# A change to a kernel

A Trainium2 kernel in raw Bass. Each change is traced through the code before it is run; then its result is given, and at the end why.

## The inputs

From the reference program:

~~~python
D_MODEL = 1024
BATCH = 1
SEQ = 256
DEPTH = 2
CHUNK = 64
D_MIX = D_MODEL
POOL_WINDOWS = (2, 4, 8, 16)
N_POOL_GROUPS = len(POOL_WINDOWS)
D_POOL = D_MIX // 4
POOL_GC = D_POOL // N_POOL_GROUPS
D_SGU = D_MIX // 2
SGU_HEADS = 4
SGU_HD = D_SGU // SGU_HEADS
SGU_BLOCK = 128
D_CONV = D_MIX - D_POOL - D_SGU
CONV_W = 3
D_IN = D_POOL + 2 * D_SGU + 3 * D_CONV
SPLITS = (D_POOL, D_POOL + D_SGU, D_POOL + 2 * D_SGU, D_POOL + 2 * D_SGU + D_CONV, D_POOL + 2 * D_SGU + 2 * D_CONV)
D_FF = (7 * D_MODEL) // 2
N_EXPERTS = 8
TOP_K = 2
N_DENSE = (DEPTH + 1) // 2
N_MOE = DEPTH // 2
EPS = 1e-6
Q_BLOCK = 128
D_MIX_2 = D_MODEL
N_HEADS = 8
QK_NOPE = 64
QK_ROPE = 32
QK_DIM = QK_NOPE + QK_ROPE
V_DIM = 64
Q_LORA = 384
KV_LORA = 256
ATTN_W = N_HEADS * V_DIM
CONV_W_2 = D_MIX_2 - ATTN_W
CONV_K = 31
D_FF_2 = 2816
ROPE_THETA = 10000.0
IN_COLS = Q_LORA + KV_LORA + QK_ROPE + 2 * CONV_W_2
_drawn_inputs = setup_inputs
def setup_inputs(seed=0):
    out = dict(first_inputs(seed))
    for name, value in second_inputs(seed + 1).items():
        if name != "x":
            out[name + "_2"] = value
    return out
def setup_inputs(seed=0):
    import zlib
    import numpy as np
    out = dict(_drawn_inputs(seed))
    spreads = {}
    factors = {'sgu_ln_b': 2.846,
     'router_b': 3.614,
     'ffn1_norm_2': 4.349,
     'mix_norm_2': 4.208,
     'q_latent_norm_2': 8.0,
     'kv_latent_norm_2': 8.0,
     'q_norm_2': 8.0,
     'k_norm_2': 8.0,
     'conv_ln_g_2': 4.111,
     'conv_ln_b_2': 4.411,
     'ffn2_norm_2': 5.109}
    for name, (base, spread) in spreads.items():
        noise = np.random.default_rng([zlib.crc32(name.encode()), seed]).standard_normal(out[name].shape)
        drawn = base * np.exp(spread * noise) if base else spread * noise
        out[name] = __import__('jax').numpy.asarray(drawn.astype(out[name].dtype))
    for name, factor in factors.items():
        out[name] = (out[name] * factor).astype(out[name].dtype)
    return out
~~~

## The kernel

This version passes the check below. Parts that the changes do not touch are left out, as marked.

~~~python
from contextlib import ExitStack
import numpy as np
import concourse.bass as bass
from concourse import mybir
F32 = mybir.dt.float32
F32R = mybir.dt.float32r
I32 = mybir.dt.int32
ACT = mybir.ActivationFunctionType
ALU = mybir.AluOpType
AX = mybir.AxisListType.X
P = 128
T = 256
TT = T // P
D = 1024
KD = D // P
F1 = 3584
F2 = 2816
FW = 256
NE = 8
PIECE = KD * FW
RING = 6
HRING = 3
EPS = 1e-6
DP, DS, DC = 256, 512, 256
WINDOWS = (2, 4, 8, 16)
PAD = 16
SH = 4
CW = 3
NH, QK, NOPE, ROPE, VD = 8, 96, 64, 32, 64
# ... lines 30 to 33 left out
NEG = -1e30
SCALE = float(QK) ** -0.5
THETA = 10000.0
STEPS1 = F1 // FW
# ... lines 38 to 44 stand in the diff
MIX2_SIZES = (KD * FW,) * 6 + (KD * 160, 2 * D, 2 * NH * QK, NH * QK) + (2 * D,) * 4
MIX2_WHOLE = range(4, 10)
def rope_tables():
    pos = np.arange(T, dtype=np.float32)
# ... lines 49 to 54 left out
    def stage(kind, layer, pieces, steps=0, **more):
        stages.append(dict(kind=kind, layer=layer, Q=len(stages), **at, **more))
# ... lines 57 to 74 left out
def build(nc, A, rope, out):
    stages = plan()
    with ExitStack() as ctx:
        def sb(name, shape, dt=F32):
            return ctx.enter_context(nc.sbuf_tensor(name, shape, dt))
# ... lines 80 to 85 left out
        xn = sb("xn", [P, TT, D])
        xhl = sb("xhl", [P, KD, 2 * T], F32R)
        xh, xl = xhl[:, :, 0:T], xhl[:, :, T:2 * T]
# ... lines 89 to 94 left out
        ident = sb("ident", [P, P])
# ... lines 96 to 98 left out
        before = sb("before", [P, P])
# ... lines 100 to 109 left out
        gains = sb("gains", [P, D])
        lng = sb("lng", [P, DS])
        lnb = sb("lnb", [P, DS])
        psc = sb("psc", [P, DP])
        poolw = sb("poolw", [P, 2, 2, P])
        wsT = sb("wsT", [P, 2, SH, P])
        qkg = sb("qkg", [P, 2, 2, QK])
        routw = sb("routw", [P, KD, NE])
# ... lines 118 to 127 stand in the diff
        hstd = sb("hstd", [P, 2, TT, NH])
        hrstd = sb("hrstd", [P, 2, TT, NH])
        nmax = sb("nmax", [P, TT * NH])
        psum_p = sb("psum_p", [P, TT * NH])
# ... lines 132 to 162 left out
        s1 = Scratch()
# ... lines 164 to 166 left out
        w8 = s1("w8", [P, 2, PAD + T])
        w16 = s1("w16", [P, 2, PAD + T])
        dT = s1("dT", [P, 2, T])
        gcT = s1("gcT", [P, 2, T])
        zpad = s1("zpad", [P, 2, CW - 1 + T])
        zc = s1("zc", [P, 2, T])
        gb = s1("gb", [P, TT, DC])
# ... lines 174 to 179 stand in the diff
        yh = s2("yh", [P, D], F32R)
        yl = s2("yl", [P, D], F32R)
        pick = s2("pick", [P, TT, P], F32R)
        pickT = s2("pickT", [P, T], F32R)
        s3 = Scratch()
        qk = s3("qk", [P, TT, 2 * NH, QK])
        xT = nc.alloc_sbuf_tensor_at("xT", [P, KD, T], F32, offset=base)
# ... lines 187 to 200 left out
        sums = s3("sums", [P, 2, TT, NH])
# ... lines 202 to 208 left out
        banks = ctx.enter_context(nc.psum_tensor("banks", [P, 8, 512], F32))
        bank = [banks[:, i, :] for i in range(8)]
# ... lines 211 to 214 left out
        R_BANK = 5
        class Ring:
            def __init__(self, tag):
# ... lines 218 to 220 left out
                self.multiplied = sem(f"{tag}multiplied")
# ... lines 222 to 236 left out
        main = Ring("")
# ... lines 238 to 248 left out
        rbc_done = sem("rbc_done")
# ... lines 250 to 262 left out
        def ev(name):
            if name not in E:
                E[name] = sem(name)
            return E[name]
# ... lines 267 to 289 left out
        real = [st for st in stages if st["kind"] != "post"]
# ... lines 291 to 295 left out
        for st in real:
# ... lines 297 to 309 left out
        def col(name, i, n=1):
            tile, at = where[name]
            return chan[:, tile, at + i:at + i + n]
        def after(st):
            return next((n for n in stages[st["Q"] + 1:] if n["kind"] != "post"), None)
        def weights_of(st):
            l = st["layer"]
            if st["kind"] == "ffn1":
                return A["ffn_w_gate"], A["ffn_w_up"], A["ffn_w_down"]
# ... lines 319 to 328 stand in the diff
            return b[:, :].rearrange("p (s t) -> p s t", s=2)
        def both(b):
            return banks[:, b:b + 2, 0:T]
        def rbc_over(n):
# ... lines 333 to 336 left out
        def sp_load(sp, S, c, i, src, n):
            if not isinstance(i, int) or c >= RING:
                sp.wait_ge(S.multiplied, c - RING + 1 + 6 * i)
# ... lines 340 to 351 left out
        def sp_ffn(sp, S, st, wg, wu, wd, e=0):
# ... lines 353 to 400 left out
        def act_hi(act, S, c, i, n=PIECE):
            act.wait_ge(S.raw_full[c % RING], 16 * (c // RING + 1 + i))
            if not isinstance(i, int) or c >= HRING:
                act.wait_ge(S.multiplied, split_back(S, c, HRING) + 1 + 6 * i)
            nc.scalar.copy(hi[:, hslot(S, c), 0:n], raw[:, c % RING, 0:n]).then_inc(S.hi_done, 1)
# ... lines 406 to 466 left out
        def act_norm(act, st):
            M, post = st["M"], post_before(st)
            nc.scalar.preload_act_table(ACT.Sqrt)
            for k in range(KD):
                act.wait_ge(turned, 4 * M + k // 2 + 1)
                nc.scalar.activation(xh[:, k, :], bank[TURN[k // 2]][:, k % 2 * T:(k % 2 + 1) * T], ACT.Copy,
                                     scale=col(("gain", M), k)).then_inc(xh_done, 1)
            for t in range(TT):
# ... lines 475 to 478 left out
                nc.scalar.activation(junk[:, t, :], x[:, t, :], ACT.Square,
                                     accum_out=ssq[:, t:t + 1]).then_inc(ssq_done, 1)
            if post:
                for t in range(TT):
                    act.wait_ge(ev("xg_done"), TT * post["layer"] + t + 1)
                    act.wait_ge(ssq_done, TT * M + t + 1)
                    nc.scalar.activation(junk[:, t, :], xn[:, t, :], ACT.Square,
                                         accum_out=ssq[:, 2 + t:3 + t]).then_inc(ev("post_ssq"), 1)
# ... lines 487 to 490 left out
        def act_last_norm(act):
            nc.scalar.preload_act_table(ACT.Sqrt)
            for t in range(TT):
                act.wait_ge(x_done, 4 * len(real))
                nc.scalar.activation(junk[:, t, :], x[:, t, :], ACT.Square,
                                     accum_out=ssq[:, t:t + 1]).then_inc(ssq_done, 1)
            act.wait_ge(var_done, len(real) + 1)
            nc.scalar.activation(std[:, 0:2], var[:, 0:2], ACT.Sqrt).then_inc(std_done, 1)
# ... lines 499 to 506 left out
        def act_experts(act, S, st):
# ... lines 508 to 514 left out
            def expert(e, last):
# ... lines 516 to 533 left out
                act.wait_ge(S.multiplied, B + 3 * n + 6 * i0)
                for b in range(2):
                    nc.scalar.copy(yh[:, 512 * b:512 * b + 512], bank[2 + b][:, :]).then_inc(S.yh_done, 1)
                if not last:
# ... lines 538 to 540 left out
                    act_hi(act, S, gate_at(B, 1) + 1, i1)
                    act_hi(act, S, rows_at(B, 0), i1)
                    act_round_h(act, S, rows_at(B, -1), i1, S0 + n, st["S"])
            with act.Fori(0, NE - 1) as e:
                expert(e, False)
            expert(NE - 1, True)
        def act_mix1(act, st):
# ... lines 548 to 580 stand in the diff
            nc.scalar.preload_act_table(ACT.Sigmoid)
            act_hi(act, main, B + 2, 0)
            act.wait_ge(xl_done, 8 * (st["M"] + 1))
            for k in range(KD):
                nc.scalar.activation(xT[:, k, :], bank[TURN[k // 2]][:, k % 2 * T:(k % 2 + 1) * T], ACT.Copy,
                                     scale=col(("gain", st["M"]), k)).then_inc(ev("xT_done"), 1)
            for c in range(4):
# ... lines 588 to 590 left out
                nc.scalar.activation(acc[:, c, :], upad[:, c, 0:T], ACT.Identity, scale=col(("cw2", l), c),
                                     bias=col(("cb", l), c)).then_inc(ev("gate_act"), 1)
                if c == 0:
                    act_hi(act, main, B + 3, 0)
            def latent(c, b, half, gain):
                nc.scalar.activation(latT[:, c, :], bank[b][:, half * T:half * T + T], ACT.Copy,
                                     scale=gain).then_inc(ev("lat_out"), 1)
            def squared(c, b, half):
                nc.scalar.activation(latsq[:, c, :], bank[b][:, half * T:half * T + T],
                                     ACT.Square).then_inc(ev("lat_out"), 1)
            act.wait_ge(main.multiplied, B + 5)
# ... lines 602 to 605 left out
            act.wait_ge(main.multiplied, B + 6)
# ... lines 607 to 611 left out
            act.wait_ge(main.multiplied, B + 7)
# ... lines 613 to 617 left out
            def head_squares(b, d, g, t, h):
                for i in range(4):
                    ins = nc.scalar.activation(junk[:, 0, 128 * i:128 * i + d], bank[b][:, i * (P if g else QK):
                                               i * (P if g else QK) + d], ACT.Square,
                                               accum_out=sums[:, g, t, 4 * h + i:4 * h + i + 1])
                ins.then_inc(ev("head_sq"), 1)
            for n, (h, t) in enumerate(HALVES):
                if n < 3:
                    act.wait_ge(ev("qkv_mm"), 6 * l + n + 1)
                else:
                    act.wait_ge(main.multiplied, B + 8)
# ... lines 629 to 631 left out
                if n == 1:
                    act.wait_ge(ev("mix2_var"), 4 * l + 1)
                    nc.scalar.activation(std[:, 2:6], var[:, 2:6], ACT.Sqrt).then_inc(ev("mix2_std"), 1)
            act.wait_ge(ev("mix2_var"), 4 * l + 2)
            nc.scalar.activation(hstd[:, 1], hvar[:, 1], ACT.Sqrt).then_inc(ev("mix2_std"), 1)
# ... lines 637 to 661 left out
            for i in range(NH + 1):
                if i < NH:
# ... lines 664 to 667 left out
                    for t in range(TT):
                        c0, c1 = (0, P) if t == 0 else (P, 3 * P)
                        nc.scalar.activation(prob[:, h % 2, c0:c1], bank[h % 2][:, c0:c1], ACT.Exp,
                                             bias=negm[:, 2 * h + t:2 * h + t + 1], scale=prq[:, t, h:h + 1],
                                             accum_out=psum_p[:, t * NH + h:t * NH + h + 1]).then_inc(ev("exp_out"), 1)
# ... lines 673 to 686 left out
            for b in range(2):
                act.wait_ge(ev("cat_turned"), 4 * l + 3 + b)
                for i in range(2):
                    c = 2 * b + i
                    nc.scalar.activation(acc[:, c, :], bank[b][:, i * T:i * T + T], ACT.Silu,
                                         scale=col(("clg", l), c), bias=col(("clb", l), c)).then_inc(achain, 1)
# ... lines 693 to 779 left out
        def pe_last_rows(pe, st, c, ah, al):
            pe.wait_ge(main.lo_done, split_no(main, c) + 1)
            r, hr = c % RING, hslot(main, c)
            nxt = after(st)
            for n, (h, t) in enumerate(((0, 0), (0, 1), (1, 0), (1, 1))):
                if n == 3 and nxt:
                    pe_turn_x(pe, nxt["M"], 0)
                tk = slice(t * P, t * P + P)
                for s in range(2):
                    wgt = slice(s * D + h * 512, s * D + h * 512 + 512)
                    for a, w in ((ah, hi[:, hr]), (ah, lo[:, r]), (al, hi[:, hr])):
                        mm = pe.matmul(bank[DOWN[2 * t + h]][:, :], a[:, s, tk], w[:, wgt], start=False,
                                       stop=(s == 1 and a is al), skip_group_check=True)
                mm.then_inc(down_part if n < 3 else main.multiplied, 1)
            if nxt:
                pe_turn_x(pe, nxt["M"], 1)
        def pe_turn_r(pe, st):
            n = sum(s["kind"] != "moe" for s in real[:st["M"]])
            pe.wait_ge(rb_done, n + 1)
            for t in range(TT):
                mm = pe.transpose(bank[R_BANK][:, t * P:t * P + P], rb[:, t, :], ident[:, :])
            mm.then_inc(rb_turned, 1)
        def pe_rows(pe, S, c, i, ah, al, nt, first=False, last=False):
            pe.wait_ge(S.lo_done, split_no(S, c) + 1 + 6 * i)
            r, hr = c % RING, hslot(S, c)
            for s in range(2):
                for t in range(nt):
                    tk = slice(t * P, t * P + P)
                    for h in range(2):
                        o = bank[DOWN[2 * t + h]][:, :]
                        wgt = slice(s * D + h * 512, s * D + h * 512 + 512)
                        pe.matmul(o, ah[:, s, tk], hi[:, hr, wgt], start=(first and s == 0), stop=False,
                                  skip_group_check=True)
                        pe.matmul(o, ah[:, s, tk], lo[:, r, wgt], start=False, stop=False, skip_group_check=True)
                    for h in range(2):
                        o = bank[DOWN[2 * t + h]][:, :]
                        wgt = slice(s * D + h * 512, s * D + h * 512 + 512)
                        mm = pe.matmul(o, al[:, s, tk], hi[:, hr, wgt], start=False, stop=(last and s == 1),
                                       skip_group_check=True)
            return mm.then_inc(S.multiplied, 1)
# ... lines 820 to 879 left out
        def pe_turn(pe, src, banks, chunks, signal):
            for k in chunks:
                for t in range(TT):
                    o = bank[banks[k // 2]][:, k % 2 * T + t * P:k % 2 * T + t * P + P]
                    mm = pe.transpose(o, src[:, t, k * P:k * P + P], ident[:, :])
                if k % 2 or k == chunks[-1]:
                    mm.then_inc(signal, 1)
# ... lines 887 to 955 left out
            with pe.Fori(0, NE - 1) as e:
                expert(e, False)
            expert(NE - 1, True)
        def pe_mix1(pe, st):
# ... lines 960 to 1000 stand in the diff
            for k in range(KD):
                mm = pe.matmul(out, raw[:, c % RING, k * row + a0:k * row + a0 + n], xT[:, k, :], start=(k == 0),
                               stop=(k == KD - 1))
            return mm
        def pe_mix2(pe, st):
            B, l = st["B"], st["layer"]
            for m in range(4):
                if m == 2:
                    pe.wait_ge(ev("xT_done"), 8 * (l + 1))
                pe_cols(pe, main, B + m, 0, m, T).then_inc(main.multiplied, 1)
                if m == 0:
                    pe_turn_r(pe, st)
            for m, b in ((4, 4), (5, 6)):
# ... lines 1014 to 1016 left out
                mm.then_inc(main.multiplied, 1)
            pe_raw_wait(pe, B + 6)
            pe_whole_cols(pe, B + 6, 160, 0, P, bank[7][:, 0:T])
            pe_whole_cols(pe, B + 6, 160, P, ROPE, bank[7][0:ROPE, T:2 * T]).then_inc(main.multiplied, 1)
# ... lines 1021 to 1024 left out
            for n, (h, t) in enumerate(HALVES):
# ... lines 1026 to 1028 left out
                mm.then_inc(ev("qkv_mm") if n < 3 else main.multiplied, 1)
# ... lines 1030 to 1045 left out
            for n, (h, t) in enumerate(HALVES):
                for k in range(3):
# ... lines 1048 to 1050 left out
                    if n == 3 and k >= 1:
                        mm.then_inc(main.multiplied, 1)
# ... lines 1053 to 1181 left out
        def _(pool):
            g = nc.gpsimd
            n = 0
            def link(ins):
                nonlocal n
                n += 1
                ins.then_inc(pchain, 1)
                pool.wait_ge(pchain, n)
# ... lines 1190 to 1218 left out
            assert len(small) == N_SMALL
            for dst, src in small:
                pool.dma_start(dst, src).then_inc(ev("small_in"), 16)
            for r in range(2):
# ... lines 1223 to 1229 stand in the diff
            pool.wait_ge(ev("moe_xn"), TT)
            load_gain(1)
            for g in range(2):
                pool.wait_ge(ev("xg_done"), TT * (g + 1))
                load_gain(2 + g)
        @block.vector
        def _(dve):
            v = nc.vector
            count = [0]
            def note(ins):
                count[0] += 1
                ins.then_inc(chain, 1)
            def settle():
                dve.wait_ge(chain, count[0])
            def link(ins):
                note(ins)
                settle()
# ... lines 1247 to 1250 left out
            def lo_piece(S, c, i, n=PIECE):
                dve.wait_ge(S.hi_done, split_no(S, c) + 1 + 6 * i)
                v.tensor_tensor(lo[:, c % RING, 0:n], raw[:, c % RING, 0:n], hi[:, hslot(S, c), 0:n].bitcast(F32),
                                ALU.subtract).then_inc(S.lo_done, 1)
            def hidden(S, c, i, t):
                dve.wait_ge(S.sg_done, t + 1)
                dve.wait_ge(S.multiplied, c + 1 + 6 * i)
                dve.wait_ge(S.hl_done, t)
                v.tensor_tensor(hf[:, 0, :], sg[:, 0, :], bank[UP][:, 0:FW], ALU.mult).then_inc(S.hf_done, 1)
            def rest_h(S, t):
                dve.wait_ge(S.hh_done, t + 1)
                v.tensor_tensor(hl[:, :, 0:P], turned_h(), hh[:, :, 0:P].bitcast(F32),
                                ALU.subtract).then_inc(S.hl_done, 1)
# ... lines 1264 to 1272 left out
            def ffn(st):
                B, n, S0, F0 = st["B"], st["n"], st["S"], st["F"]
                def gate(j):
                    dve.wait_ge(part_done, 2 * F0 + 2 * j + 1)
                    v.tensor_tensor(gsum[:, :, :], both(GATE2), part[:, :, :], ALU.add).then_inc(gsum_made, 1)
                    dve.wait_ge(gsum_made, F0 + j + 1)
                    v.tensor_tensor(gsum[:, :, :], gsum[:, :, :], rbc_over(2), ALU.mult).then_inc(gsum_done, 1)
                def scale(j):
# ... lines 1281 to 1319 left out
            def join(st, factor, end):
                nxt = after(st)
                for n, (h, t) in enumerate(((0, 0), (0, 1), (1, 0), (1, 1))):
# ... lines 1323 to 1329 left out
                    v.scalar_tensor_tensor(xs, bank[DOWN[2 * t + h]][:, :], factor, xs, ALU.mult,
                                           ALU.add).then_inc(x_done, 1)
# ... lines 1332 to 1334 left out
            def norm(st):
                M, post = st["M"], post_before(st)
                if post:
                    dve.wait_ge(gain_in, 16 * (post["layer"] + 2))
                    dve.wait_ge(x_done, 4 * M)
                    for t in range(TT):
                        v.tensor_tensor(xn[:, t, :], x[:, t, :], gains[:, :], ALU.mult).then_inc(ev("xg_done"), 1)
                dve.wait_ge(ssq_done, TT * M + TT)
                if post:
                    v.tensor_scalar(var[:, 2:4], ssq[:, 0:2], 1.0 / D, EPS, ALU.mult, ALU.add).then_inc(ev("post_var"), 1)
# ... lines 1345 to 1349 left out
                    v.tensor_scalar(var[:, 0:2], rstd[:, 4:6], 1.0 / D, EPS, ALU.mult, ALU.add).then_inc(var_done, 1)
                else:
                    v.tensor_scalar(var[:, 0:2], ssq[:, 0:2], 1.0 / D, EPS, ALU.mult, ALU.add).then_inc(var_done, 1)
# ... lines 1353 to 1362 left out
                for t in range(TT):
                    ins = v.tensor_scalar(rb[:, t, :], ones[:, :], rstd[:, t:t + 1], None, ALU.mult)
                ins.then_inc(rb_done, 1)
# ... lines 1366 to 1370 left out
                v.tensor_copy(rbc[:, :], bank[R_BANK][:, 0:T]).then_inc(rbc_done, 1)
                dve.wait_ge(rbc_done, n + 1)
            def last_norm():
                M = len(real)
                dve.wait_ge(ssq_done, TT * M + TT)
                v.tensor_scalar(var[:, 0:2], ssq[:, 0:2], 1.0 / D, EPS, ALU.mult, ALU.add).then_inc(var_done, 1)
# ... lines 1377 to 1379 left out
                for t in range(TT):
                    v.scalar_tensor_tensor(x[:, t, :], x[:, t, :], rstd[:, t:t + 1], gains[:, :], ALU.mult,
                                           ALU.mult).then_inc(ev("out_ready"), 1)
            def turned_rest(dst, src, gain, high, signal):
                v.scalar_tensor_tensor(dst, src, gain, high.bitcast(F32), ALU.mult, ALU.subtract).then_inc(signal, 1)
            def mix1(st):
# ... lines 1386 to 1425 stand in the diff
                N = PAD + T
                link(v.tensor_tensor(w2[:, :, 1:N], apad[:, :, 1:N], apad[:, :, 0:N - 1], ALU.add))
                link(v.tensor_tensor(w4[:, :, 3:N], w2[:, :, 3:N], w2[:, :, 1:N - 2], ALU.add))
                link(v.tensor_tensor(w8[:, 1, 7:N], w4[:, 1, 7:N], w4[:, 1, 3:N - 4], ALU.add))
                link(v.tensor_tensor(w16[:, 1, 15:N], w8[:, 1, 15:N], w8[:, 1, 7:N - 8], ALU.add))
                for g, wsum in enumerate((w2, w4, w8, w16)):
                    pr, c = slice(g % 2 * 64, g % 2 * 64 + 64), g // 2
# ... lines 1433 to 1439 stand in the diff
                    "p (c t) -> p c t", c=2), ALU.mult))
                for c in range(2):
                    note(v.tensor_scalar(zc[:, c, :], zpad[:, c, 0:T], col(("cw", l), c), None, ALU.mult))
                settle()
                for k in range(1, CW):
                    for c in range(2):
                        ins = v.scalar_tensor_tensor(zc[:, c, :], zpad[:, c, k:k + T], col(("cw", l), 2 * k + c),
                                                     zc[:, c, :], ALU.mult, ALU.add)
# ... lines 1448 to 1461 stand in the diff
                dve.wait_ge(ev("conv_out"), l + 1)
                dve.wait_ge(ev("gb_out"), 2 * (l + 1))
# ... lines 1464 to 1486 stand in the diff
            def router(st):
                lo_router = v.tensor_tensor
                dve.wait_ge(ev("rwh_out"), 1)
                lo_router(rwl[:], routw[:], rwh[:].bitcast(F32), ALU.subtract).then_inc(ev("rwl_out"), 1)
                dve.wait_ge(gain_in, 16)
                for t in range(TT):
                    v.scalar_tensor_tensor(xn[:, t, :], x[:, t, :], rstd[:, t:t + 1], gains[:, :], ALU.mult,
                                           ALU.mult).then_inc(ev("moe_xn"), 1)
                for t in range(TT):
                    dve.wait_ge(ev("h2h_out"), t + 1)
                    v.tensor_tensor(h2l[:, t, :], xn[:, t, :], h2h[:, t, :].bitcast(F32),
                                    ALU.subtract).then_inc(ev("h2l_out"), 1)
# ... lines 1499 to 1517 left out
                for t in range(TT):
                    ins = v.tensor_scalar(ex[:, t, :], logit[:, t, :], top[:, t:t + 1], None, ALU.subtract)
                ins.then_inc(ev("shifted"), 1)
# ... lines 1521 to 1551 left out
            def experts(S, st, pass_):
# ... lines 1553 to 1559 left out
                def add(e, b):
# ... lines 1561 to 1603 left out
            def mix2(st):
# ... lines 1605 to 1649 left out
                vars_ = var[:, 2:6].rearrange("p (g t) -> p g t", g=2)
                soft(v.tensor_tensor(vars_, stat, r2t[:, :].unsqueeze(1).to_broadcast([P, 2, TT]), ALU.mult))
                for g, n in enumerate((QL, KVL)):
                    ins = v.tensor_scalar(vars_[:, g, :], vars_[:, g, :], 1.0 / n, EPS, ALU.mult, ALU.add)
                ins.then_inc(ev("mix2_var"), 1)
                for t in range(TT):
                    ins = v.tensor_scalar(kpe[:, t, :], bank[R_BANK][:, T + 32 + t * ROPE:T + 32 + t * ROPE + ROPE],
# ... lines 1657 to 1691 left out
                for t in range(TT):
                    ks = qk[:, t, NH:2 * NH, 0:NOPE]
                    note(v.tensor_tensor(ks, ks, rks[:, t, :].unsqueeze(2).to_broadcast([P, NH, NOPE]), ALU.mult))
                    ins = v.tensor_tensor(qk[:, t, NH:2 * NH, NOPE:QK], kpe[:, t, :].unsqueeze(1).to_broadcast(
# ... lines 1696 to 1714 left out
                for t in range(TT):
                    xa, xb = qk[:, t, 0:NH, NOPE:NOPE + half], qk[:, t, 0:NH, NOPE + half:QK]
                    v.tensor_tensor(xa, rt[:, 0, t, :, :], rt[:, 1, t, :, :], ALU.subtract)
                    ins = v.tensor_tensor(xb, rt[:, 2, t, :, :], rt[:, 3, t, :, :], ALU.add)
# ... lines 1719 to 1747 left out
                for t in range(TT):
                    ins = v.tensor_tensor(xn[:, t, 0:512].rearrange("p (h d) -> p h d", h=NH),
# ... lines 1750 to 1768 left out
                for t in range(TT):
                    ins = v.tensor_scalar(xn[:, t, 512:1024], bank[6 + t][:, :], bna[:, t, 0:1], rstd[:, 2 + t:3 + t],
# ... lines 1771 to 1839 left out
N_SMALL = 8
# ... lines 1841 to 1850 left out
def by_cols(w, c0, n):
    return w[:, c0:c0 + n].reshape(-1, P, n).transpose(1, 0, 2).reshape(P, -1)
def by_picks(w, cols):
    return by_cols(np.concatenate([w[:, c:c + n] for c, n in cols], axis=1), 0, sum(n for _, n in cols))
def by_rows(w, r0, n):
    return w[r0:r0 + n].reshape(-1, P, w.shape[1]).transpose(1, 0, 2).reshape(P, -1)
def gate_pieces(w):
    return np.stack([by_cols(w, c, FW) for c in range(0, w.shape[1], FW)])
def down_pieces(w):
# ... lines 1860 to 1866 stand in the diff
            + [by_rows(a["w_out_2"][l], r, FW) for r in range(0, D, FW)] for l in range(2)]
    a["mix1_pieces"] = np.stack([np.stack(p) for p in mix1])
    a["mix2_pieces"] = np.stack([np.concatenate([p.reshape(-1) for p in ps]) for ps in mix2])
    for name in ("w_in", "w_out", "w_in_2", "w_uq_2", "w_ukv_2", "w_out_2"):
# ... lines 1871 to 1890 left out
~~~

## The check

Each version is built for the chip and then run in the instruction-level simulator with its race detector on. The run must end, and the outputs must be finite and agree with the reference within bounds. A version can fail by a data race, a semaphore race, a deadlock, NaN or inf, wrong values, a read of memory that it has not written, or a refusal by the build. The simulator fills memory that was never written with NaN and refuses most reads of bytes that still belong to an earlier tile. The race detector takes semaphore waits and drains, with what follows from them, as order. Queue order serves between TensorE's matmuls and transposes, except in the row-tile case below; on another engine it does not order a compute instruction's write after an earlier compute instruction's read, whatever the distance. It also counts as data races, when nothing orders them, two engines on one PSUM bank and 32-partition quadrant, reads included; two matmuls from different row tiles of one tiling mode into one bank and quadrant; and two Pool instructions in which different Q7 cores both read or both write the same 16 partitions, the cores being counted from each operand's start partition. A wait on an engine's compute instruction covers its earlier compute instructions. Most reads of SBUF or PSUM bytes last written under another tensor's name are refused, padding included.

## Change 1, to the kernel above

~~~diff
--- before.py
+++ after.py
@@ -38,7 +38,8 @@
 STEPS2 = F2 // FW
 MIX1_PIECES = 12
 MIX2_PIECES = 14
-MIX1_COLS = (768, 1024, 0, 1536, 1792, 1280, 256, 512)
+MIX1_COLS = (0, 1536, 1792, 1280, 768, 1024, 256, 512)
+MIX1_ROWS = (0, 768, 256, 512)
 CONV_A, CONV_G = QL + KVL + ROPE, QL + KVL + ROPE + 512
 MIX2_COLS = tuple(((CONV_G + c, P), (CONV_A + c, P)) for c in range(0, 512, P)) + (
     ((QL, KVL),), ((0, 256),), ((256, P), (QL + KVL, ROPE)))
@@ -118,10 +119,10 @@
         rwh = sb("rwh", [P, KD, NE], F32R)
         rwl = sb("rwl", [P, KD, NE], F32R)
         routb = sb("routb", [P, NE])
-        ssq = sb("ssq", [P, 8])
-        var = sb("var", [P, 8])
-        std = sb("std", [P, 8])
-        rstd = sb("rstd", [P, 8])
+        ssq = sb("ssq", [P, 16])
+        var = sb("var", [P, 16])
+        std = sb("std", [P, 16])
+        rstd = sb("rstd", [P, 16])
         bns = sb("bns", [P, TT, 2, 6])
         bna = sb("bna", [P, TT, 2])
         hvar = sb("hvar", [P, 2, TT, NH])
@@ -174,6 +175,8 @@
         u1 = s1("u1", [P, TT, DS])
         vn = s1("vn", [P, TT, DS])
         y1 = s1("y1", [P, TT, D])
+        yahl = s1("yahl", [P, 4, 2 * T], F32R)
+        yah, yal = yahl[:, :, 0:T], yahl[:, :, T:2 * T]
         s2 = Scratch()
         h2h = s2("h2h", [P, TT, D], F32R)
         h2l = s2("h2l", [P, TT, D], F32R)
@@ -319,10 +322,11 @@
             w = "ffn1" if st["kind"] == "ffn2a" else "ffn2"
             return A[f"{w}_w_gate_2"][l], A[f"{w}_w_up_2"][l], A[f"{w}_w_down_2"][l]
         HALVES = ((0, 0), (0, 1), (1, 0), (1, 1))
-        MIX1_BANKS = (0, 1, 6, 7, 2, 3, 4, 5)
+        MIX1_BANKS = (6, 7, 2, 3, 0, 1, 6, 7)
+        EDGES, MIDDLE = (0, 1, 6, 7), (2, 3, 4, 5)
         KV_BANKS = ((0, 2), (1, 3))
         Q_BANKS = ((4, 6), (5, 7))
-        Y_BANKS = (0, 1, 6, 7)
+        Y_BANKS = (4, 0, 1, 5)
         def bank_end(c, n):
             return min(n, c // 2 * 2 + 2)
         def whole(b):
@@ -548,33 +552,41 @@
             B, l = st["B"], st["layer"]
             for m in range(2, 6):
                 act_hi(act, main, B + m, 0)
-            act_hi(act, main, B + 6, 0)
-            act.wait_ge(ev("v_var"), l + 1)
-            nc.scalar.activation(std[:, 2:4], var[:, 2:4], ACT.Sqrt).then_inc(ev("v_std"), 1)
-            act_hi(act, main, B + 7, 0)
-            act_hi(act, main, B + 8, 0)
-            act.wait_ge(main.multiplied, B + 6)
+            act.wait_ge(main.multiplied, B + 4)
             act.wait_ge(rt_done, st["M"] + 1)
             for t in range(TT):
                 nc.scalar.activation(gb[:, t, :], bank[3][:, t * 256:t * 256 + 256], ACT.Copy,
                                      scale=rstd[:, t:t + 1]).then_inc(ev("gb_out"), 1)
+            act_hi(act, main, B + 6, 0)
+            def squares(groups, n):
+                act.wait_ge(ev("y_raw"), 2 * l + n)
+                for t in range(TT):
+                    for g, c0, c1 in groups:
+                        nc.scalar.activation(xn[:, t, c0:c1], y1[:, t, c0:c1], ACT.Square,
+                                             accum_out=ssq[:, 8 + 3 * t + g:9 + 3 * t + g]).then_inc(ev("y_sq"), 1)
+            def turned_y(dst, chunks, n):
+                for k in chunks:
+                    act.wait_ge(ev("y_turned"), 4 * l + n + (k % 4 // 2 if n else k // 4) + 1)
+                    nc.scalar.activation(dst(k), bank[Y_BANKS[k // 2]][:, k % 2 * T:(k % 2 + 1) * T], ACT.Copy,
+                                         scale=col(("group", l), k)).then_inc(ev("yh_out"), 1)
+            squares(((0, 0, DP), (2, DP + DS, D)), 1)
+            act.wait_ge(ev("y_var"), 2 * l + 1)
+            nc.scalar.activation(std[:, 8:14], var[:, 8:14], ACT.Sqrt).then_inc(ev("y_std"), 1)
+            act_hi(act, main, B + 7, 0)
+            act.wait_ge(ev("v_var"), l + 1)
+            nc.scalar.activation(std[:, 2:4], var[:, 2:4], ACT.Sqrt).then_inc(ev("v_std"), 1)
+            act_hi(act, main, B + 8, 0)
+            turned_y(lambda k: yah[:, k % 4 if k < 2 else k - 4, :], EDGES, 0)
             for i in range(2):
+                act.wait_ge(main.multiplied, B + 7 + i)
+                for t in range(TT):
+                    nc.scalar.activation(u1[:, t, i * 256:i * 256 + 256], bank[6 + i][:, t * 256:t * 256 + 256],
+                                         ACT.Copy, scale=rstd[:, t:t + 1]).then_inc(ev("u_out"), 1)
                 act_hi(act, main, B + 9 + i, 0)
-                act.wait_ge(main.multiplied, B + 7 + i)
-                for t in range(TT):
-                    nc.scalar.activation(u1[:, t, i * 256:i * 256 + 256], bank[4 + i][:, t * 256:t * 256 + 256],
-                                         ACT.Copy, scale=rstd[:, t:t + 1]).then_inc(ev("u_out"), 1)
-            act.wait_ge(ev("y_raw"), l + 1)
-            for t in range(TT):
-                for g, (c0, c1) in enumerate(((0, DP), (DP, DP + DS), (DP + DS, D))):
-                    nc.scalar.activation(xn[:, t, c0:c1], y1[:, t, c0:c1], ACT.Square,
-                                         accum_out=ssq[:, 2 + 3 * t + g:3 + 3 * t + g]).then_inc(ev("y_sq"), 1)
-            act.wait_ge(ev("y_var"), l + 1)
-            nc.scalar.activation(std[:, 2:8], var[:, 2:8], ACT.Sqrt).then_inc(ev("y_std"), 1)
-            for k in range(KD):
-                act.wait_ge(ev("y_turned"), 4 * l + k // 2 + 1)
-                nc.scalar.activation(xh[:, k, :], bank[Y_BANKS[k // 2]][:, k % 2 * T:(k % 2 + 1) * T], ACT.Copy,
-                                     scale=col(("group", l), k)).then_inc(ev("yh_out"), 1)
+            squares(((1, DP, DP + DS),), 2)
+            act.wait_ge(ev("y_var"), 2 * l + 2)
+            nc.scalar.activation(std[:, 8:14], var[:, 8:14], ACT.Sqrt).then_inc(ev("y_std"), 1)
+            turned_y(lambda k: xh[:, k, :], MIDDLE, 2)
             act_hi(act, main, B + 11, 0)
         def act_mix2(act, st):
             B, l = st["B"], st["layer"]
@@ -960,41 +972,47 @@
             B, l = st["B"], st["layer"]
             for m in range(8):
                 n, bk = B + m, MIX1_BANKS[m]
-                if m == 1:
-                    pe_turn_r(pe, st)
-                if m == 7:
-                    pe.wait_ge(rbc_done, sum(s["kind"] != "moe" for s in real[:st["M"]]) + 1)
-                if m in (2, 3, 4):
+                if m < 3:
                     pe_cols(pe, main, n, 0, bk, T).then_inc(main.multiplied, 1)
                 else:
+                    if m == 6:
+                        pe.wait_ge(ev("y_raw"), 2 * l + 1)
                     pe.wait_ge(main.lo_done, split_no(main, n) + 1)
                     pe_toks(pe, main, n, (bk, bk), FW).then_inc(main.multiplied, 1)
+                if m == 0:
+                    pe_turn_r(pe, st)
+                if m == 2:
+                    pe.wait_ge(ev("pool_in"), l + 1)
+                    pe.wait_ge(ev("poolw_in"), 64)
+                    for t in range(TT):
+                        for c in range(2):
+                            mm = pe.matmul(bank[6][:, t * 256 + c * P:t * 256 + c * P + P], dT[:, c, t * P:t * P + P],
+                                           poolw[:, l, c, :], start=True, stop=True)
+                    mm.then_inc(ev("pool_out"), 1)
+                if m == 3:
+                    pe.wait_ge(ev("conv_in"), l + 1)
+                    for t in range(TT):
+                        for c in range(2):
+                            mm = pe.transpose(bank[7][:, t * 256 + c * P:t * 256 + c * P + P],
+                                              zc[:, c, t * P:t * P + P], ident[:, :])
+                    mm.then_inc(ev("conv_out"), 1)
+                if m == 5:
+                    pe.wait_ge(ev("y_ready"), 2 * l + 1)
+                    pe_turn(pe, y1, Y_BANKS, EDGES, ev("y_turned"))
             pe.wait_ge(ev("vn_out"), 2 * (l + 1))
             for t in range(TT):
                 for h in range(SH):
                     mm = pe.matmul(bank[t][:, h * P:h * P + P], wsT[:, l, h, :], vn[:, t, h * P:h * P + P],
                                    start=True, stop=True)
                 mm.then_inc(ev("sgu_out"), 1)
-            pe.wait_ge(ev("pool_in"), l + 1)
-            pe.wait_ge(ev("poolw_in"), 64)
-            for t in range(TT):
-                for c in range(2):
-                    mm = pe.matmul(bank[6][:, t * 256 + c * P:t * 256 + c * P + P], dT[:, c, t * P:t * P + P],
-                                   poolw[:, l, c, :], start=True, stop=True)
-            mm.then_inc(ev("pool_out"), 1)
-            pe.wait_ge(ev("conv_in"), l + 1)
-            for t in range(TT):
-                for c in range(2):
-                    mm = pe.transpose(bank[7][:, t * 256 + c * P:t * 256 + c * P + P], zc[:, c, t * P:t * P + P],
-                                      ident[:, :])
-            mm.then_inc(ev("conv_out"), 1)
-            pe.wait_ge(ev("y_ready"), l + 1)
-            pe_turn(pe, y1, Y_BANKS, range(KD), ev("y_turned"))
+            pe.wait_ge(ev("yl_out"), 8 * l + 4)
+            pe_rows(pe, main, B + 8, 0, yah[:, 0:2, :], yal[:, 0:2, :], TT, first=True)
+            pe.wait_ge(ev("y_ready"), 2 * (l + 1))
+            pe_turn(pe, y1, Y_BANKS, MIDDLE, ev("y_turned"))
+            pe_rows(pe, main, B + 9, 0, yah[:, 2:4, :], yal[:, 2:4, :], TT)
             pe.wait_ge(ev("yl_out"), 8 * (l + 1))
-            for m in range(3):
-                pe_rows(pe, main, B + 8 + m, 0, xh[:, 2 * m:2 * m + 2, :], xl[:, 2 * m:2 * m + 2, :], TT,
-                        first=(m == 0))
-            pe_last_rows(pe, st, B + 11, xh[:, 6:8, :], xl[:, 6:8, :])
+            pe_rows(pe, main, B + 10, 0, xh[:, 2:4, :], xl[:, 2:4, :], TT)
+            pe_last_rows(pe, st, B + 11, xh[:, 4:6, :], xl[:, 4:6, :])
         def pe_raw_wait(pe, c):
             pe.wait_ge(main.raw_full[c % RING], 16 * (c // RING + 1))
         def pe_whole_cols(pe, c, row, a0, n, out):
@@ -1223,7 +1241,7 @@
                 for l in range(2):
                     pool.dma_start(poolw[64 * r:64 * r + 64, l, :, 64 * r:64 * r + 64],
                                   A["pool_w"][l, r::2].rearrange("c i o -> i c o")).then_inc(ev("poolw_in"), 16)
-            pool.wait_ge(ev("y_raw"), 1)
+            pool.wait_ge(ev("y_raw"), 2)
             for dst, name in ((lng, "sgu_ln_g"), (lnb, "sgu_ln_b"), (psc, "pool_scale")):
                 pool.dma_start(dst[:], A[name][1].partition_broadcast(P)).then_inc(ev("small1_in"), 16)
             load_gain(0)
@@ -1386,40 +1404,9 @@
                 B, l = st["B"], st["layer"]
                 note(v.memset(apad[:, :, 0:PAD], 0.0))
                 link(v.memset(zpad[:, :, 0:CW - 1], 0.0))
-                for m in range(2, 5):
-                    lo_piece(main, B + m, 0)
-                dve.wait_ge(main.multiplied, B + 2)
-                for t in range(TT):
-                    for b in range(2):
-                        note(v.bn_stats(bns[:, t, b, :], bank[b][:, t * 256:t * 256 + 256]))
-                settle()
-                for t in range(TT):
-                    note(v.bn_aggr(bna[:, t, :], bns[:, t, :, :]))
-                settle()
-                link(v.tensor_tensor(rstd[:, 4:6], rstd[:, 0:2], rstd[:, 0:2], ALU.mult))
-                link(v.tensor_tensor(rstd[:, 4:6], rstd[:, 4:6], bna[:, :, 1], ALU.mult))
-                v.tensor_scalar(var[:, 2:4], rstd[:, 4:6], EPS, None, ALU.add).then_inc(ev("v_var"), 1)
-                lo_piece(main, B + 5, 0)
-                lo_piece(main, B + 6, 0)
-                dve.wait_ge(ev("v_std"), l + 1)
-                link(v.reciprocal(rstd[:, 2:4], std[:, 2:4]))
-                link(v.tensor_tensor(rstd[:, 2:4], rstd[:, 2:4], rstd[:, 0:2], ALU.mult))
-                for t in range(TT):
-                    for b in range(2):
-                        note(v.tensor_scalar(vn[:, t, b * 256:b * 256 + 256], bank[b][:, t * 256:t * 256 + 256],
-                                             bna[:, t, 0:1], rstd[:, 2 + t:3 + t], ALU.subtract, ALU.mult))
-                settle()
-                if l == 0:
-                    dve.wait_ge(ev("small_in"), 16 * N_SMALL)
-                else:
-                    dve.wait_ge(ev("small1_in"), 48)
-                for t in range(TT):
-                    note(v.tensor_tensor(vn[:, t, :], vn[:, t, :], lng[:, :], ALU.mult))
-                settle()
-                for t in range(TT):
-                    v.tensor_tensor(vn[:, t, :], vn[:, t, :], lnb[:, :], ALU.add).then_inc(ev("vn_out"), 1)
-                lo_piece(main, B + 7, 0)
-                dve.wait_ge(main.multiplied, B + 3)
+                lo_piece(main, B + 2, 0)
+                lo_piece(main, B + 3, 0)
+                dve.wait_ge(main.multiplied, B + 1)
                 note(v.tensor_tensor(apad[:, :, PAD:], bank[6][:, :].rearrange("p (c t) -> p c t", c=2), rbc_over(2),
                                      ALU.mult))
                 link(v.tensor_tensor(rbc2[:, :], rbc[:, :], rbc[:, :], ALU.mult))
@@ -1433,7 +1420,8 @@
                     note(v.tensor_tensor(dT[pr, c, :], wsum[pr, c, PAD:N], invc[pr, c, :], ALU.mult))
                 settle()
                 v.tensor_tensor(dT[:, :, :], dT[:, :, :], apad[:, :, PAD:N], ALU.subtract).then_inc(ev("pool_in"), 1)
-                dve.wait_ge(main.multiplied, B + 5)
+                lo_piece(main, B + 4, 0)
+                dve.wait_ge(main.multiplied, B + 3)
                 link(v.tensor_tensor(gcT[:, :, :], bank[7][:, :].rearrange("p (c t) -> p c t", c=2),
                                      rbc2[:, :].unsqueeze(1).to_broadcast([P, 2, T]), ALU.mult))
                 link(v.tensor_tensor(zpad[:, :, CW - 1:], gcT[:, :, :], bank[2][:, :].rearrange(
@@ -1448,14 +1436,11 @@
                         note(ins)
                     settle()
                 mark(ev("conv_in"))
-                for m in range(8, 11):
-                    lo_piece(main, B + m, 0)
-                dve.wait_ge(ev("sgu_out"), 2 * (l + 1))
-                dve.wait_ge(ev("u_out"), 4 * (l + 1))
-                for t in range(TT):
-                    for h in range(SH):
-                        v.scalar_tensor_tensor(y1[:, t, DP + h * P:DP + h * P + P], bank[t][:, h * P:h * P + P],
-                                               col(("sb", l), h), u1[:, t, h * P:h * P + P], ALU.add, ALU.mult)
+                lo_piece(main, B + 5, 0)
+                if l == 0:
+                    dve.wait_ge(ev("small_in"), 16 * N_SMALL)
+                else:
+                    dve.wait_ge(ev("small1_in"), 48)
                 dve.wait_ge(ev("pool_out"), l + 1)
                 for t in range(TT):
                     v.tensor_tensor(y1[:, t, 0:DP], bank[6][:, t * 256:t * 256 + 256], psc[:, :], ALU.mult)
@@ -1464,23 +1449,65 @@
                 for t in range(TT):
                     ins = v.tensor_tensor(y1[:, t, DP + DS:D], gb[:, t, :], bank[7][:, t * 256:t * 256 + 256], ALU.mult)
                 ins.then_inc(ev("y_raw"), 1)
-                dve.wait_ge(ev("y_sq"), 6 * (l + 1))
-                sums = ssq[:, 2:8].rearrange("p (t g) -> p t g", t=2)
-                vars_ = var[:, 2:8].rearrange("p (t g) -> p t g", t=2)
-                for g, n in enumerate((DP, DS, DC)):
-                    ins = v.tensor_scalar(vars_[:, :, g], sums[:, :, g], 1.0 / n, EPS, ALU.mult, ALU.add)
-                ins.then_inc(ev("y_var"), 1)
-                dve.wait_ge(ev("y_std"), l + 1)
-                link(v.reciprocal(rstd[:, 2:8], std[:, 2:8]))
-                for t in range(TT):
-                    for g, (c0, c1) in enumerate(((0, DP), (DP, DP + DS), (DP + DS, D))):
-                        ins = v.tensor_scalar(y1[:, t, c0:c1], y1[:, t, c0:c1], rstd[:, 2 + 3 * t + g:3 + 3 * t + g],
-                                              None, ALU.mult)
-                ins.then_inc(ev("y_ready"), 1)
-                for k in range(KD):
-                    dve.wait_ge(ev("yh_out"), 8 * l + bank_end(k, KD))
-                    turned_rest(xl[:, k, :], bank[Y_BANKS[k // 2]][:, k % 2 * T:(k % 2 + 1) * T],
-                                col(("group", l), k), xh[:, k, :], ev("yl_out"))
+                lo_piece(main, B + 6, 0)
+                sums = ssq[:, 8:14].rearrange("p (t g) -> p t g", t=2)
+                vars_ = var[:, 8:14].rearrange("p (t g) -> p t g", t=2)
+                def group_norm(groups, squares, n):
+                    dve.wait_ge(ev("y_sq"), squares)
+                    for g, c0, c1 in groups:
+                        ins = v.tensor_scalar(vars_[:, :, g], sums[:, :, g], 1.0 / (c1 - c0), EPS, ALU.mult, ALU.add)
+                    ins.then_inc(ev("y_var"), 1)
+                    dve.wait_ge(ev("y_std"), 2 * l + n)
+                    link(v.reciprocal(rstd[:, 8:14], std[:, 8:14]))
+                    for t in range(TT):
+                        for g, c0, c1 in groups:
+                            ins = v.tensor_scalar(y1[:, t, c0:c1], y1[:, t, c0:c1],
+                                                  rstd[:, 8 + 3 * t + g:9 + 3 * t + g], None, ALU.mult)
+                    ins.then_inc(ev("y_ready"), 1)
+                def rest_y(dst, high, chunks, n):
+                    for i, k in enumerate(chunks):
+                        dve.wait_ge(ev("yh_out"), 8 * l + n + i // 2 * 2 + 2)
+                        turned_rest(dst(k), bank[Y_BANKS[k // 2]][:, k % 2 * T:(k % 2 + 1) * T],
+                                    col(("group", l), k), high(k), ev("yl_out"))
+                group_norm(((0, 0, DP), (2, DP + DS, D)), 6 * l + 4, 1)
+                dve.wait_ge(main.multiplied, B + 6)
+                for t in range(TT):
+                    for b in range(2):
+                        note(v.bn_stats(bns[:, t, b, :], bank[b][:, t * 256:t * 256 + 256]))
+                settle()
+                for t in range(TT):
+                    note(v.bn_aggr(bna[:, t, :], bns[:, t, :, :]))
+                settle()
+                link(v.tensor_tensor(rstd[:, 4:6], rstd[:, 0:2], rstd[:, 0:2], ALU.mult))
+                link(v.tensor_tensor(rstd[:, 4:6], rstd[:, 4:6], bna[:, :, 1], ALU.mult))
+                v.tensor_scalar(var[:, 2:4], rstd[:, 4:6], EPS, None, ALU.add).then_inc(ev("v_var"), 1)
+                lo_piece(main, B + 7, 0)
+                dve.wait_ge(ev("v_std"), l + 1)
+                link(v.reciprocal(rstd[:, 2:4], std[:, 2:4]))
+                link(v.tensor_tensor(rstd[:, 2:4], rstd[:, 2:4], rstd[:, 0:2], ALU.mult))
+                for t in range(TT):
+                    for b in range(2):
+                        note(v.tensor_scalar(vn[:, t, b * 256:b * 256 + 256], bank[b][:, t * 256:t * 256 + 256],
+                                             bna[:, t, 0:1], rstd[:, 2 + t:3 + t], ALU.subtract, ALU.mult))
+                settle()
+                for t in range(TT):
+                    note(v.tensor_tensor(vn[:, t, :], vn[:, t, :], lng[:, :], ALU.mult))
+                settle()
+                for t in range(TT):
+                    v.tensor_tensor(vn[:, t, :], vn[:, t, :], lnb[:, :], ALU.add).then_inc(ev("vn_out"), 1)
+                rest_y(lambda k: yal[:, k if k < 2 else k - 4, :], lambda k: yah[:, k if k < 2 else k - 4, :], EDGES, 0)
+                lo_piece(main, B + 8, 0)
+                lo_piece(main, B + 9, 0)
+                dve.wait_ge(ev("sgu_out"), 2 * (l + 1))
+                dve.wait_ge(ev("u_out"), 4 * (l + 1))
+                for t in range(TT):
+                    for h in range(SH):
+                        ins = v.scalar_tensor_tensor(y1[:, t, DP + h * P:DP + h * P + P], bank[t][:, h * P:h * P + P],
+                                                     col(("sb", l), h), u1[:, t, h * P:h * P + P], ALU.add, ALU.mult)
+                ins.then_inc(ev("y_raw"), 1)
+                group_norm(((1, DP, DP + DS),), 6 * l + 6, 2)
+                lo_piece(main, B + 10, 0)
+                rest_y(lambda k: xl[:, k, :], lambda k: xh[:, k, :], MIDDLE, 4)
                 lo_piece(main, B + 11, 0)
                 lo_piece(main, B + MIX1_PIECES, 0)
                 join(st, 1.0, B + MIX1_PIECES)
@@ -1860,7 +1887,7 @@
     return np.stack([by_rows(w, r, FW) for r in range(0, w.shape[0], FW)])
 def laid_out(inputs):
     a = {name: np.asarray(inputs[name]) for name in NAMES}
-    mix1 = [[by_cols(a["w_in"][l], c, FW) for c in MIX1_COLS] + [by_rows(a["w_out"][l], r, FW) for r in range(0, D, FW)]
+    mix1 = [[by_cols(a["w_in"][l], c, FW) for c in MIX1_COLS] + [by_rows(a["w_out"][l], r, FW) for r in MIX1_ROWS]
             for l in range(2)]
     mix2 = [[by_picks(a["w_in_2"][l], cols) for cols in MIX2_COLS]
             + [by_rows(a["w_ukv_2"][l], 0, 256), by_rows(a["w_uq_2"][l], 0, 256), by_rows(a["w_uq_2"][l], 256, 128)]
~~~

### Trace

1. The diff, hunk by hunk.
 - `MIX1_COLS` is reordered, and `MIX1_ROWS = (0, 768, 256, 512)` is new.
 - `ssq`, `var`, `std`, `rstd` grow from 8 to 16 columns.
 - `yahl` [P,4,512] F32R joins scratch `s1`, with views `yah` and `yal`.
 - `MIX1_BANKS` becomes (6,7,2,3,0,1,6,7) and `Y_BANKS` (4,0,1,5). `EDGES` and `MIDDLE` are new.
 - `act_mix1`: `gb` moves earlier, `u1` reads banks 6 and 7, and squares, Sqrt and turned copies are each done in two passes.
 - `pe_mix1`: pool and conv matmuls move into the loop. The edge transposes come after m=5, and the output rows are split.
 - Pool waits for `y_raw` 2 instead of 1.
 - The DVE's `mix1` is reordered, with `group_norm` and `rest_y` called twice.
 - `laid_out` uses `MIX1_ROWS`.

2. Do weights and banks match? m=0 holds columns 0 in bank 6, which feeds `apad`. m=1 (1536) goes to bank 7, for `gcT`. m=2 (1792) goes to bank 2, for `zpad`. m=3 (1280) goes to bank 3, for `gb`. m=4 and 5 (768, 1024) go to banks 0 and 1, for `bn_stats`. m=6 and 7 (256, 512) go to banks 6 and 7, for `u1`. Each has the same column set and consumer as before. Output rows: B+8 is rows 0 with chunks 0,1. B+9 is rows 768 with chunks 6,7, held in `yah[:, 2:4]`. B+10 is rows 256 with `xh[:, 2:4]`, and B+11 is rows 512 with `xh[:, 4:6]`. The pairing agrees.

3. Transpose counts. `pe_turn` over `EDGES` increments at k=1 and k=7, giving `y_turned` 4l+2. ACT waits 4l+1 for k=0,1 and 4l+2 for k=6,7. Over `MIDDLE` it increments at k=3 (4l+3) and k=5 (4l+4). ACT's value is `4*l + 2 + (k % 4 // 2) + 1`: for k=2 this is 4l+4 and for k=4 it is 4l+3. The two are swapped, but k=2 comes first and waits for the larger count, so all later reads are covered. `yh_out` waits are 8l+2, 8l+4, 8l+6, 8l+8 against four plus four increments, which fits.

4. Ring progress. `act_hi(B+5)` needs `multiplied` B+3, meaning m=2 done, and m=2 needs only earlier pieces. PE then waits for `pool_in`. The DVE reaches it after `lo_piece` B+2, B+3 and `multiplied` B+1, and B+3's hi part needs B+1. `lo_piece(B+4)` needs m=1 done. `conv_in` needs m=2 done, and it is signalled before the DVE asks for B+5. `gb` waits for B+4, which is m=3 with lo B+3 already issued. `hi(B+6)` needs B+4. No cycle up to the first `y_raw`.

5. Later progress. PE after m=5 waits for `y_ready` 2l+1. ACT's `squares` gives four `y_sq`, matching `6 * l + 4`. The DVE writes variances, ACT takes the root, and the DVE scales and signals. Lo B+4 and B+5 are ready by then. The DVE's `multiplied` B+6 follows from m=5. `v_var` comes after hi B+7 on ACT; that needs B+5, so no cycle. U pieces m=6 and 7 need lo B+6 and B+7; B+7 sits before the `v_std` wait and its hi precedes `v_var`'s wait. hi B+9 and B+10 follow m=6 and m=7. The second pass adds two `y_sq`, reaching 6l+6. Counts fit.

6. PSUM reuse. The pool matmuls overwrite bank 6 after `pool_in`, which follows the `apad` read. The conv transposes overwrite bank 7 after `conv_in`. m=6 waits `y_raw` 2l+1, after both banks are read. The middle transposes write banks 0 and 1 after the second `y_ready`, which follows the SGU reads. Banks 4 and 5 are read by ACT and DVE before `yl_out` 8l+4, which gates the rows. The Trainium skill's PSUM page makes two engines in one bank and quadrant a collision, so the start of the stage matters as well. m=0 now writes bank 6 through `pe_cols`, whose waits and the value of `TURN` are left out. Mixer 2 writes banks 0 and 1 before its `xT_done` wait, so `TURN` appears to avoid those and may include bank 6. Whether `pe_cols` waits for every `xl_done` is not printed. This stays open.

7. Now the statistics columns. `vars_ = var[:, 8:14]` viewed as (t g), t=2, g=3. The first call is `group_norm(((0, 0, DP), (2, DP + DS, D)), 6 * l + 4, 1)`. Its loop writes `vars_[:, :, 0]`, columns 8 and 11, and `vars_[:, :, 2]`, columns 10 and 13. Who writes columns 9 and 12 before the first read? Group 1 is written only by `group_norm(((1, DP, DP + DS),), 6 * l + 6, 2)`, much later.

8. ACT, released by `y_var` 2l+1, executes `nc.scalar.activation(std[:, 8:14], var[:, 8:14], ACT.Sqrt)`. That is all six columns, 9 and 12 included. At l=0 no printed line has written these: other uses are `var[:, 0:2]`, `2:4` and `2:6`, and columns 8 to 15 did not exist before this change. `var` is its own `sb` tensor, so nothing else stands there under its name. The diff adds no memset. The old code wrote all of columns 2 to 7 before its Sqrt. A clearing line in omitted setup cannot be ruled out.

9. What follows: columns 9 and 12 hold the NaN fill; if the read were let through, Sqrt would copy NaN into `std`, and `link(v.reciprocal(rstd[:, 8:14], std[:, 8:14]))` would carry it on. The scaling uses only groups 0 and 2, and the second pass overwrites group 1, so outputs would stay finite. The read itself is of unwritten bytes and certain on every schedule. At l=1 the columns hold old values and are harmless.

10. Remaining places. `yahl` adds 8 KiB to `s1`; the total cannot be formed. `yah` and `yal` are written by ACT and DVE before `yl_out` 8l+4 lets PE read them. Pool's `y_raw` 2 comes after the second signal of layer 0, past the uses of `lng`, `lnb` and `psc`. No deadlock: layer 1 waits for `small1_in` after those loads are free to start.

11. Weighing. The possible race on bank 6 rests on unseen lines. The Sqrt over six columns when only four are written is plain in the printed code and is met on the first mixer-1 stage. The forecast is a refused read of never-written memory in `var[:, 9]` and `var[:, 12]`; the same fault could be reported as NaN on the way.

Verdict before the run: it reads memory that it has not written, or goes out of bounds (chance of passing: 12 in 100).

### Result

The version read memory that it had not written, or went out of bounds.

~~~text
RuntimeError: Attempt to read data for sbuf tensor var (id: 45) accessed memory that's partially uninitialized
~~~

## Trying a fix

Steps 7 and 8 found it. The message's `var` is the input of the first Sqrt over `var[:, 8:14]`; "partially uninitialized" fits columns 9 and 12 alone lacking a writer. A defined value must stand there before `y_var`. One memset in `mix1` supplies it, and `std` and `rstd` then follow.

~~~diff
--- before.py
+++ after.py
@@ -1403,4 +1403,5 @@
             def mix1(st):
                 B, l = st["B"], st["layer"]
+                note(v.memset(var[:, 8:14], 1.0))
                 note(v.memset(apad[:, :, 0:PAD], 0.0))
                 link(v.memset(zpad[:, :, 0:CW - 1], 0.0))
~~~

The Sqrt now reads six written columns; the two spare roots stay finite and unused, and the second pass replaces them. The `link` after the memset settles it before the variances are written. At layer 1 the memset follows the DVE's wait for `y_std` 2 of layer 0, so the earlier Sqrt reads are past. The chain count grows by one inside `note`. The remaining risk is a hidden fault, chiefly bank 6 being written by m=0 while turned chunks are still read. Chance of passing: 80 in 100.

The patched version passed the check.

The run confirms that columns 9 and 12 were all that lacked a value; the patched version was not run on a chip. "alone lacking a writer" holds only up to the first Sqrt: the second pass writes them later. The memset only quiets the check: ACT still takes the root of two columns that no one uses. It costs one DVE instruction per stage; narrowing both the Sqrt and the reciprocal to their own groups was open.

## Why change 1 failed

The rule comes from the message: the simulator refuses a read like this Sqrt's of bytes never written. The old code kept it, since it wrote the variances of all three groups before its one Sqrt. The change split the writes into two passes but left the Sqrt and the reciprocal at full range.

On a chip (not run) the printed code shows only a checker objection. Sqrt and reciprocal work element by element, the first pass scales with columns 8, 10, 11 and 13 of `rstd`, and the second pass rewrites group 1's variance, root and reciprocal before use. Leftover values in columns 9 and 12 never reach `y1`.

The trace in hindsight. The forecast was right, and steps 7 and 8 decided it. Step 6 rested on left-out lines: its doubt about bank 6 at the start of the stage is settled for the simulator, since the patched version keeps `MIX1_BANKS` and passes. Step 8 also allowed for an unseen clearing line, and the message rules that out. The swapped `y_turned` waits of step 3 were harmless as stated; the patched version keeps them.

To carry over. When writes that were made together are split into passes, check that every instruction still at full range, such as the Sqrt and the reciprocal here, reads only bytes that something before it has written, be it a pass or a memset.
